# A change to a kernel

A Trainium2 kernel in raw Bass. Each change is traced through the code before it is run; then its result is given, and at the end why.

## The inputs

From the reference program:

~~~python
D_MODEL = 1024
BATCH = 1
SEQ = 512
DEPTH = 1
DEC_BATCH = 8
DEC_SEQ = 4
PAST_LEN = 2048
PAGE_SIZE = 128
SSD_HEADS = 8
SSD_HEAD_DIM = 64
SSD_INNER = SSD_HEADS * SSD_HEAD_DIM
SSD_GROUPS = 2
SSD_STATE = 128
SSD_CONV = 4
SSD_CHUNK = 128
CONV_DIM = SSD_INNER + 2 * SSD_GROUPS * SSD_STATE
ATT_HEADS = 8
ATT_HEAD_DIM = 64
ATT_INNER = ATT_HEADS * ATT_HEAD_DIM
IDX_HEADS = 8
IDX_DIM = 64
TOPK_MAX = 256
Q_BLOCK = 128
N_BUCKETS = 32
MAX_DISTANCE = 128
MEM_TOKENS = 256
MEM_HEADS = 4
MEM_HEAD_DIM = 128
MEM_INNER = MEM_HEADS * MEM_HEAD_DIM
PEER_HEADS = 8
PEER_KEYS = 128
PEER_EXPERTS = PEER_KEYS * PEER_KEYS
PEER_HALF = 128
PEER_QDIM = 2 * PEER_HALF
PEER_TOPK = 16
PEER_BLOCK = 128
MIX_WIDTH = SSD_INNER + ATT_INNER
IN_SPLITS = (SSD_INNER, CONV_DIM, SSD_HEADS, ATT_INNER, ATT_INNER, ATT_INNER, IDX_HEADS * IDX_DIM, IDX_DIM, IDX_HEADS)
IN_COLS = sum(IN_SPLITS)
ALPHA = (2.0 * DEPTH) ** 0.25
BETA = (8.0 * DEPTH) ** -0.25
LN_EPS = 1e-5
~~~

The reference program's inputs, by name, type and shape:

~~~text
x_prompt: float32 [1, 512, 1024]
mem_prompt: float32 [1, 256, 1024]
x_sample: float32 [8, 4, 1024]
cache_k: float32 [161, 128, 8, 64]
cache_v: float32 [161, 128, 8, 64]
cache_kidx: float32 [161, 128, 64]
cache_mem_k: float32 [8, 256, 4, 128]
cache_mem_v: float32 [8, 256, 4, 128]
state_ssm: float32 [8, 8, 64, 128]
state_conv: float32 [8, 3, 1024]
page_table: int32 [8, 16]
w_in: float32 [1024, 3664]
conv_w: float32 [4, 1024]
conv_b: float32 [1024]
dt_bias: float32 [8]
a_log: float32 [8]
d_skip: float32 [8]
ssd_norm_w: float32 [512]
rel_bias: float32 [32, 8]
w_out: float32 [1024, 1024]
ln1_g: float32 [1024]
ln1_b: float32 [1024]
w_cq: float32 [1024, 512]
w_ck: float32 [1024, 512]
w_cv: float32 [1024, 512]
w_co: float32 [512, 1024]
ln2_g: float32 [1024]
ln2_b: float32 [1024]
peer_wq: float32 [1024, 2048]
peer_subkeys: float32 [8, 2, 128, 128]
peer_u: float32 [16384, 1024]
peer_v: float32 [16384, 1024]
ln3_g: float32 [1024]
ln3_b: float32 [1024]
~~~

## The kernel

This version passes the check below. Parts that the changes do not touch are left out, as marked.

~~~python
import itertools
from contextlib import ExitStack
import numpy as np
import concourse.bass as bass
from concourse import mybir
F32 = mybir.dt.float32
F32R = mybir.dt.float32r
I32 = mybir.dt.int32
U32 = mybir.dt.uint32
ALU = mybir.AluOpType
ACT = mybir.ActivationFunctionType
AX_X = mybir.AxisListType.X
P = 128
D = 1024
KD = D // P
SEQ, NB, TS = 512, 8, 4
NS = NB * TS
# ... lines 18 to 20 left out
STILE = NTILE - 1
H, HD = 8, 64
CONV = 1024
NPAGE, PAGE = 16, 128
PAST = NPAGE * PAGE
NKEY = PAST + NS
NBUCKET = 32
KV_RING, KV_STEP = 12, 256
# ... lines 29 to 66 left out
class Ctx:
    def __init__(self, nc, A):
        self.nc, self.A = nc, A
        self.stack, self.sems = ExitStack(), []
        self.psum = self.stack.enter_context(nc.psum_tensor("psum", [P, 8, 512], F32))
# ... lines 72 to 74 left out
    def keep(self, stack, name, shape, side="left"):
        return stack.enter_context(self.nc.sbuf_tensor(name, shape, F32, side=side))
# ... lines 77 to 124 left out
def load_unit(c, eng, n):
    steps, pages = PAST // KV_STEP, KV_STEP // PAGE
    i, b = n // (NB // 2), n % (NB // 2)
    kind, g, q = i // (2 * steps), i // steps % 2, i % steps
# ... lines 129 to 141 left out
def unit(kind, i, b):
# ... lines 143 to 153 left out
def key_step(c, i):
# ... lines 155 to 165 left out
    for b in range(HB):
        pe.wait_ge(*arrived(c, unit(0, i, b)))
    for k in range(4):
        for b in range(HB):
            kk = kv_slot(c, unit(0, i, b)).rearrange("p (j k n) -> p k j n", j=KV_STEP // PAGE, k=4)
# ... lines 171 to 199 left out
def stage_front(c):
# ... lines 201 to 203 left out
    with ExitStack() as es:
        def sb(name, shape, dt=F32):
            return es.enter_context(nc.sbuf_tensor(name, shape, dt))
# ... lines 207 to 245 left out
        parts = c.qT[:, 0, 0:512]
# ... lines 247 to 260 left out
        names = ("const", "conv_in", "wsmall_in", "state_conv_in", "mem_in", "stT_in", "stN_in", "bias_in", "filled",
                 "emptied", "pad", "crow_st", "mem_st", "bias_st")
        f = {n: c.sem("front_" + n, n in ("const", "crow_st", "mem_st")) for n in names}
# ... lines 264 to 275 left out
        names = ("const", "q_ready", "idx_mm", "relu", "wx", "wv_mm", "w_ready", "sel_mm", "past")
        ix = {n: c.sem("sidx_" + n, n == "const") for n in names}
# ... lines 278 to 297 left out
        with nc.Block() as block:
# ... lines 299 to 375 left out
            def _(pe):
# ... lines 377 to 399 left out
                def small_rows():
                    dst = take(("smallrow",))
                    pe.wait_ge(f["emptied"], at[("small", 1)] + 1)
                    pe.wait_ge(f["const"], 16 * CONSTS)
                    for t in range(NTILE):
                        ins = nc.tensor.transpose(dst[0:rows(t), t * NSMALL:(t + 1) * NSMALL],
                                                  c.kiT[0:NSMALL, cols(t)], c.ident[0:NSMALL, 0:NSMALL])
# ... lines 407 to 419 left out
                def fold_rows(kind):
                    dst = take((kind + "sum",))
                    pe.wait_ge(f["emptied"], at[(kind, STILE)] + 1)
                    nc.tensor.matmul(dst[0:NS], c.fold[:], parts, start=True, stop=True).then_inc(f["filled"], 1)
# ... lines 424 to 428 left out
                def conv_rows(i):
                    dst = take(("crow", i))
                    pe.wait_ge(f["emptied"], at[("x", 7, 1)] + 1)
                    for j in range(4):
                        ins = nc.tensor.transpose(dst[0:NROWS, j * P:(j + 1) * P],
                                                  convin_s[:, 4 * i + j].rearrange("p b t -> p (b t)"), c.ident[:])
                    ins.then_inc(f["filled"], 1)
                def memory(j):
# ... lines 437 to 445 left out
                def memory_rows(j):
# ... lines 447 to 449 left out
                    for m in range(2):
                        ins = nc.tensor.transpose(dst[:, m * P:(m + 1) * P], src[:, m * P:(m + 1) * P], c.ident[:])
                    ins.then_inc(f["filled"], 1)
                def key_rows(j):
                    dst = take(("krow", j))
                    pe.wait_ge(f["emptied"], at[("k", min(j, 3), 1)] + 1)
                    if j < 4:
                        for t in range(STILE):
                            ins = nc.tensor.transpose(dst[:, t * P:(t + 1) * P], c.kT[:, j, cols(t)], c.ident[:])
                    else:
                        for i in range(4):
                            ins = nc.tensor.transpose(dst[0:NS, i * P:(i + 1) * P], c.kT[:, i, SEQ:NT], c.ident[:])
                    ins.then_inc(f["filled"], 1)
                def turn(t):
                    if t:
                        pe.wait_ge(s["h_ready"], t)
                    for k in range(6):
                        dst = bank[0][0:rows(t), k * P:(k + 1) * P] if k < 4 else \
                            bank[1][0:rows(t), (k - 4) * P:(k - 3) * P]
                        ins = nc.tensor.transpose(dst, xbcT[k][:, cols(t)], c.ident[:])
                    ins.then_inc(s["tr_mm"], 1)
                def sums(t):
                    n = rows(t)
                    tri, ones = (c.tri, c.ones) if t < STILE else (c.triS, c.onesS)
                    pe.wait_ge(s["a_ready"], t + 1)
                    nc.tensor.matmul(bank[5][0:n, 0:H], tri[0:n, 0:n], aN[0:n, t], start=True, stop=True)
                    nc.tensor.matmul(bank[5][0:n, H:2 * H], ones[0:n, 0:n], aN[0:n, t], start=True, stop=True)
                    for h in range(H):
                        nc.tensor.matmul(bank[2 + h // 4][0:n, (h % 4) * n:(h % 4 + 1) * n], aexp[0:n, h, 0:n],
                                         tri[0:n, 0:n], start=True, stop=True)
# ... lines 480 to 510 left out
                def turn_back(t):
                    n = rows(t)
                    pe.wait_ge(s["yn_ready"], t + 1)
                    for k in range(4):
                        ins = nc.tensor.transpose(bank[4][:, k * n:(k + 1) * n], y[0:n, k * P:(k + 1) * P],
                                                  c.ident[0:n, 0:n])
                    ins.then_inc(s["ynT_mm"], 1)
                def new_states():
                    pe.wait_ge(s["h_ready"], STILE)
                    for k in range(4):
                        ins = nc.tensor.transpose(bank[3][:, k * P:(k + 1) * P], hT[:, k * P:(k + 1) * P], c.ident[:])
                    ins.then_inc(s["ho_mm"], 1)
                    pe.wait_ge(s["xdd_ready"], NTILE)
                    for k in range(4):
                        ins = nc.tensor.matmul(bank[5][:, 64 + k * NB:64 + (k + 1) * NB],
                                               aexp64.rearrange("p h d -> p (h d)")[:, k * P:(k + 1) * P],
                                               c.bsel[:], start=True, stop=True)
# ... lines 528 to 543 left out
                def sample_index():
# ... lines 545 to 563 left out
                    for b in range(HB):
                        ins = nc.tensor.matmul(bank[4][b * HT:(b + 1) * HT, 0:2], wx.rearrange("r h t -> r (h t)"),
                                               c.bsel[:].rearrange("r (g b) -> r b g", g=2)[:, b],
# ... lines 567 to 597 left out
                memory(0)
                memory(1)
# ... lines 600 to 603 left out
                for t in range(1, STILE):
# ... lines 605 to 607 left out
                    memory(2 * t)
                    memory(2 * t + 1)
# ... lines 610 to 664 left out
            def _(act):
# ... lines 666 to 695 left out
                def partial(kind):
                    empty((kind, STILE), [(parts, slot((kind, STILE)))])
# ... lines 698 to 700 left out
                def memory(j):
# ... lines 702 to 763 left out
                act.wait_ge(f["const"], 16 * CONSTS)
# ... lines 765 to 777 left out
                memory(0)
                memory(1)
# ... lines 780 to 782 left out
                for t in range(1, STILE):
# ... lines 784 to 786 left out
                    memory(2 * t)
                    memory(2 * t + 1)
# ... lines 789 to 840 left out
            def _(dve):
# ... lines 842 to 846 left out
                dve.wait_ge(f["const"], 16 * CONSTS)
# ... lines 848 to 890 left out
                for g in range(2):
                    link(V.tensor_tensor(CTm[:, g], xbcT[6 + g][:, SEQ:NT].unsqueeze(1).to_broadcast([P, NB, NS]),
                                         c.bcol[:], ALU.mult), s["ctm"] if g else None)
# ... lines 894 to 897 left out
                for t in range(NTILE):
# ... lines 899 to 919 left out
                    tri = c.tri[0:n, 0:n] if not sample else c.triS[:]
                    link(V.tensor_tensor(Sm[0:n, :, 0:n],
                                         bank[5][0:n, 256:256 + 2 * n].rearrange("p (g i) -> p g i", g=2),
                                         tri.unsqueeze(1).to_broadcast([n, 2, n]), ALU.mult))
# ... lines 924 to 958 left out
                for b in range(NB):
                    link(V.tensor_scalar(xddm[:, b], xdd[0:NS, :], c.bsel[:, b:b + 1], None, ALU.mult),
# ... lines 961 to 969 left out
                def accumulate(t):
# ... lines 971 to 981 left out
                    link(V.tensor_tensor(own, own, c.low[:], ALU.mult))
                    link(V.tensor_tensor(own, own, c.lowneg[:], ALU.add))
                def sample_queries():
# ... lines 985 to 994 left out
                    dve.wait_ge(ix["const"], 16)
# ... lines 996 to 1049 left out
            def _(pool):
                for name in c.const:
                    pool.dma_start(c.const[name][:], A["k_" + name]).then_inc(f["const"], 16)
                pool.dma_start(c.vecs[:], A["vecs"].to_broadcast([P, NVEC])).then_inc(f["const"], 16)
                pool.dma_start(c.fold[:], A["att_const"][:, SAME_AT:SAME_AT + NS]).then_inc(f["const"], 16)
# ... lines 1055 to 1075 left out
                pool.dma_start(sel_const, A["att_const"][:, 0:NSEL]).then_inc(ix["const"], 16)
# ... lines 1077 to 1099 left out
def stage_attention(c):
# ... lines 1101 to 1108 left out
    with ExitStack() as es:
        def sb(name, shape, dt=F32):
            return es.enter_context(nc.sbuf_tensor(name, shape, dt))
# ... lines 1112 to 1145 left out
        with nc.Block() as block:
# ... lines 1147 to 1161 left out
            def _(pe):
# ... lines 1163 to 1168 left out
                def attend(t, between):
                    def turn(h):
# ... lines 1171 to 1174 left out
                        for k in range(t + 1):
                            ins = nc.tensor.transpose(bank[2 + h % 2][:, k * P:(k + 1) * P],
                                                      E[:, h % 2, k * P:(k + 1) * P], c.ident[:])
# ... lines 1178 to 1201 left out
                def turn_out(t):
                    pe.wait_ge(s["att"], t + 1)
                    pe.wait_ge(s["pt"], (t + 1) * H)
                    for k in range(4):
                        ins = nc.tensor.transpose(bank[2][:, k * P:(k + 1) * P], o[:, k * P:(k + 1) * P], c.ident[:])
# ... lines 1207 to 1228 left out
                def sample_turn(g):
# ... lines 1230 to 1232 left out
                    for q in range(5):
                        if 5 * g + q >= 2:
                            pe.wait_ge(z["pt"], 5 * g + q - 1)
                        for k in range(4 * q, min(4 * q + 4, NPAGE + 1)):
                            m = P if k < NPAGE else NS
                            ins = nc.tensor.transpose(bank[5 + (5 * g + q) % 2][0:m, (k % 4) * P:(k % 4 + 1) * P],
                                                      LS[:, g, k * P:k * P + m], c.ident[:])
                        ins.then_inc(z["tr_mm"], 1)
                def v_step(i):
# ... lines 1242 to 1244 left out
                    for b in range(HB):
                        pe.wait_ge(*arrived(c, unit(1, i, b)))
                    for j in range(UP):
                        for b in range(HB):
                            ins = nc.tensor.matmul(bank[7 - g][b * HT:(b + 1) * HT, :],
                                                   PTS[:, q * UP + j, b * HT:(b + 1) * HT],
                                                   slot(unit(1, i, b))[:, j * 512:(j + 1) * 512],
# ... lines 1252 to 1362 left out
            def _(dve):
# ... lines 1364 to 1397 left out
                def sample_threshold():
# ... lines 1399 to 1417 left out
                    link(V.tensor_tensor_scan(preS[:], c.ones[:, 0:1].to_broadcast([P, PART]), eqS[:], 0.0,
# ... lines 1419 to 1472 left out
def stage_mix_memory(c):
# ... lines 1474 to 1476 left out
    with ExitStack() as es:
        def sb(name, shape, dt=F32):
            return es.enter_context(nc.sbuf_tensor(name, shape, dt))
# ... lines 1480 to 1490 left out
        parts = sb("row_parts", [P, 2, 512])
        qparts = parts[:, 0]
# ... lines 1493 to 1508 left out
        with nc.Block() as block:
# ... lines 1510 to 1536 left out
            def _(pe):
# ... lines 1538 to 1556 left out
                def fold_mix():
                    pe.wait_ge(s["mix_part"], 1)
                    for half in range(2):
                        ins = nc.tensor.matmul(bank[half][0:NS, :], c.fold[:], parts[:, half], start=True, stop=True)
                    ins.then_inc(s["mix"], 1)
                def transpose_h(i, done):
# ... lines 1563 to 1566 left out
                    for k in range(KD):
                        ins = nc.tensor.transpose(bank[4 + k // 4][:, (k % 4) * n:(k % 4 + 1) * n],
                                                  c.h[0:n, i, k * P:(k + 1) * P], c.ident[0:n, 0:n])
# ... lines 1570 to 1624 left out
                def transpose_p(i):
                    n = rows(i)
                    pe.wait_ge(s["prob"], i + 1)
                    for h in range(MH):
                        for m in range(2):
                            ins = nc.tensor.transpose(bank[6 + m][:, h * n:(h + 1) * n],
                                                      Pm[0:n, i % 2, h, m * P:(m + 1) * P], c.ident[0:n, 0:n])
                    ins.then_inc(s["trp_mm"], 1)
                def transpose_sample():
                    pe.wait_ge(s["exp"], NTILE)
                    for m in range(2):
                        ins = nc.tensor.transpose(bank[7][:, m * P:(m + 1) * P],
                                                  Pm[:, last % 2, 0, m * P:(m + 1) * P], c.ident[:])
# ... lines 1638 to 1668 left out
                def back(i):
# ... lines 1670 to 1686 left out
                    for half in range(2):
                        ins = nc.tensor.matmul(bank[2 + half][0:NS, :], c.fold[:], parts[:, half], start=True, stop=True)
# ... lines 1689 to 1723 left out
            def _(act):
# ... lines 1725 to 1779 left out
                def row_parts(made, first, done):
                    act.wait_ge(made, 1)
                    for half in range(2):
                        ins = nc.scalar.activation(parts[:, half], bank[first + half][:], ACT.Copy)
# ... lines 1784 to 1904 left out
class Router:
# ... lines 1906 to 1914 left out
    def part(self, x, found, head, res, part):
        V, link, b = self.V, self.link, self.c.route
# ... lines 1917 to 1931 left out
    def convert(self, found, n):
        V, link, b = self.V, self.link, self.c.route
# ... lines 1934 to 1942 left out
    def pick(self, head, res):
        V, link, b, i = self.V, self.link, self.c.route, head % BATCH
        link(V.tensor_tensor(b.eq[:].rearrange("p q s n -> p (q s) n"),
                             b.abf[:, i].rearrange("p q s -> p (q s)").unsqueeze(2).to_broadcast([P, 2 * TOPK, TOPK]),
                             self.c.iota[:, 0:TOPK].unsqueeze(1).to_broadcast([P, 2 * TOPK, TOPK]), ALU.is_equal))
        link(V.tensor_tensor(b.eq[:], b.eq[:], b.i16f[:, i].unsqueeze(2).to_broadcast([P, 2, TOPK, TOPK]), ALU.mult))
        link(V.reduce_sum(res[:, 0:2, head * TOPK:(head + 1) * TOPK], b.eq[:], AX_X))
    def rows_of(self, res, first, n, out):
        V, link, b, s = self.V, self.link, self.c.route, slice(first, first + n)
# ... lines 1952 to 1954 left out
class RouteBuffers:
    def __init__(self, c, stack):
        def sb(name, shape, dt=F32):
            return stack.enter_context(c.nc.sbuf_tensor(name, shape, dt))
# ... lines 1959 to 1968 left out
GS = 4
NG = NKEYS // GS
GR = GS + 1
def score_programs(c, room):
    nc, A, bank = c.nc, c.A, c.bank
    NJ = 2 * PH
    RING = WQ_RING
    S, hH, hL = c.S, c.hH, c.hL
    sizes = (RING * KD * P, NJ * NKEYS, 2 * NT, 2 * ROUTED * NKEYS)
    ends = list(itertools.accumulate(sizes))
    part = [room[:, end - n:end] for n, end in zip(sizes, ends)]
    wq = c.wq
    sk = part[1].rearrange("p (j n) -> p j n", j=NJ)
    qp = part[2].rearrange("p (i n) -> p i n", i=2)
    S0 = part[3]
    SS = c.route.SS
    sk_in, q_mm, q_ev = c.sem("sk_in"), c.sem("rq_mm"), c.sem("rq_ev")
    wq_in = c.wq_in
# ... lines 1987 to 1992 stand in the diff
            gather_u(c, pool, k)
    def sp_scores(sp):
        for j in range(NJ):
            if j >= RING:
                sp.wait_ge(q_mm, j - RING + 1)
                sp.dma_start(wq[:, j % RING], A["wq_blk"][j]).then_inc(wq_in[j % RING], 16)
            if j == 1:
                sp.dma_start(sk[:], A["subkeysT"]).then_inc(sk_in, 16)
        for q in range(1, 4):
            sp.dma_start(c.h[q * NS:(q + 1) * NS, STILE], c.h[0:NS, STILE]).then_inc(c.h_rep, 16)
        for n in range(RAW):
            sp.dma_start(u[:, n], A["uT"][n]).then_inc(c.u_in[n], 16)
    def pe_scores(pe):
        def scores(j):
            pe.wait_ge(q_ev, j + 1)
            if j == 0:
                pe.wait_ge(sk_in, 16)
            if j >= 2:
# ... lines 2011 to 2029 left out
    def act_scores(act):
        def scores(j):
            act.wait_ge(s_mm, j + 1)
            if j == 2 * ROUTED:
                act.wait_ge(h_split, 2 * KD)
# ... lines 2035 to 2042 left out
        for j in range(NJ):
# ... lines 2044 to 2050 left out
            for n in (0,) if j == NJ - 2 else range(1, AHEAD) if j == NJ - 1 else ():
                act.wait_ge(c.u_in[n], 16)
                nc.scalar.activation(uH[:, n], u[:, n], ACT.Copy).then_inc(c.u_hi, 1)
        scores(NJ - 1)
    def dve_scores(dve):
        V = nc.vector
        for k in range(KD):
            V.tensor_copy(hH[:, k], c.hT[:, k, P:SEQ]).then_inc(h_split, 1)
            dve.wait_ge(h_split, 2 * k + 1)
            V.tensor_tensor(hL[:, k], c.hT[:, k, P:SEQ], hH[:, k].bitcast(F32), ALU.subtract).then_inc(h_split, 1)
        dve.wait_ge(h_split, 2 * KD)
        b = c.route
# ... lines 2063 to 2077 left out
            if h == BATCH - 1:
                router.convert(b.first, BATCH)
                for i in range(BATCH):
                    router.pick(i, c.res0)
                router.rows_of(c.res0, 0, 64, c.ids[:, 0:NG // 2, 0:GS])
                router.convert(b.second, BATCH)
                for i in range(BATCH):
                    router.pick(i, b.res)
                router.head(SS[:, 0], b.sample, 0, c.resS)
        dve.wait_ge(s_ev, 4 * PH)
    return pool_scores, sp_scores, pe_scores, act_scores, dve_scores
TB = 32
NTB = (SEQ - P) // TB
ND = SEQ - P
GCOL = GS * ND
UNIT = 4
U_STEP = 4
TSTEP = P // (UNIT * U_STEP)
LEAD = 4
STEP_COLS = ((2,) * 7 + (1,), (9, 4, 4, 4, 4, 3, 4, 3), (9, 5, 4, 4, 5, 4, 4, 5), (9, 3, 3, 2, 3, 3, 2, 3))
STEP_DOTS = ((0, 0, 1, 1, 1, 2, 2, 2), (13, 4, 3, 3, 3, 3, 4, 3), (8,) + (5,) * 7, (7, 6, 7, 8, 7, 7, 8, 8))
TAIL_DOTS = (3, 3, 3, 2, 2, 1)
RAW = 3
RU = 4
AHEAD = 3
RH = 4
RB = 3
RG = 5
PUNIT = P // UNIT
GATE_LEAD = 2
RA = 3
BY_DVE = UNIT // 2
STORES = 4
ACTS_BEHIND = 5
GATES_BEHIND = 7
NDOT = NG * GR
def at(r, step, base):
    return base if r is None else r * step + base
def dot_at(k):
    return (k // GS, k % GS) if k < NG * GS else (k - NG * GS, GS)
def gather_u(c, pool, k):
    g, s = dot_at(k)
    pool.wait_ge(c.ids_ready, 1 + min(k // 64, 2))
    if k >= RG:
        pool.wait_ge(c.dot_done, k - RG + 1)
# ... lines 2123 to 2125 left out
def low_u(c, dve, n):
    dve.wait_ge(c.u_hi, n + 1)
    if n >= RU:
        dve.wait_ge(c.u_mm, n - RU + 1)
    c.nc.vector.tensor_tensor(c.uL[:, n % RU], c.u[:, n % RAW], c.uH[:, n % RU].bitcast(F32),
                              ALU.subtract).then_inc(c.u_split, 1)
def stage_activate(c):
    nc, A, bank = c.nc, c.A, c.bank
    S, hH, hL = c.S, c.hH, c.hL
    with ExitStack() as es:
        def sb(name, shape, dt=F32):
            return es.enter_context(nc.sbuf_tensor(name, shape, dt))
        u, uH, uL = c.u, c.uH, c.uL
        u_in, u_hi, u_split = c.u_in, c.u_hi, c.u_split
        a = c.acts
        slot_ij = c.bcol[:].rearrange("p b n -> p (b n)").rearrange("p (u q t) -> p u q t", u=PUNIT, q=2)
        slot_g = [c.tri, c.low]
        b = c.route
        gsum = sb("gsum", [P, PH])
        hot = c.hT[:].rearrange("p k n -> p (k n)")[:, 0:RH * 2 * UNIT * P].rearrange("p (r t n) -> p r t n", r=RH, n=P)
        G = c.G[:].rearrange("p (a j t) -> p a j t", a=2, t=TB)
        c.u_mm, u_act, g_mm, g_ev = (c.sem(n) for n in ("u_mm", "u_act", "g_mm", "g_ev"))
        u_mm = c.u_mm
        a_stored, G_stored = c.a_stored, [c.sem(f"G_stored{i}") for i in range(2)]
        d_own, hot_ready, gated, distance = c.sem("act_dve"), c.sem("hot_ready"), c.sem("hot_gated"), c.sem("hot_distance")
        g_pre, g_exp, res_ready, res_mm, slots_ready = (c.sem("r_" + n) for n in (
            "g_pre", "g_exp", "res", "res_mm", "slots"))
        BUNIT = TB // UNIT
        NUNIT = ND // UNIT
        pool_scores, sp_scores, pe_scores, act_scores, dve_scores = score_programs(
            c, c.G[:])
# ... lines 2157 to 2166 stand in the diff
                    nc_, nd = STEP_COLS[p][st], STEP_DOTS[p][st]
                    routed, gates, first = st == (0 if p else 5), st == (0 if p else 7), st == 0 and p > 0
                    places = max(U_STEP, nc_)
                    if routed:
                        tile_pre(p)
                    for i in range(places):
                        if i < nc_:
                            columns(n)
                            n += 1
                        for _ in range(i * nd // places, (i + 1) * nd // places):
                            dot(k)
                            k += 1
                        if routed and i == 0:
                            gates_out(p)
                        if first and i < U_STEP:
                            late_picks(p, i)
                        if gates and i == 3:
                            tile_gates(p)
                        if first and i == 4:
                            slots_in(p)
                        if first and i >= 6:
                            for m in range((0, 2, 3)[i - 6], (2, 3, 4)[i - 6]):
                                hots(p, st, m)
                            for m in range((0, 1, 2)[i - 6], (1, 2, 4)[i - 6]):
                                unit(p, st, m)
                        if first and i >= 5:
                            route(p, st, i - 5)
                        if st and i < U_STEP:
                            if p:
# ... lines 2196 to 2201 stand in the diff
            tile_pre(STILE)
            for i, more in enumerate(TAIL_DOTS):
                columns(n)
                n += 1
                for _ in range(more):
                    dot(k)
                    k += 1
                flush(i)
                if i == 0:
# ... lines 2211 to 2216 stand in the diff
        def nothing(*_):
            return None
        with nc.Block() as block:
            @block.sync
            def _(sp):
                sp_scores(sp)
                def columns(n):
                    if n >= RAW:
                        sp.wait_ge(u_split, n - RAW + 1)
                        sp.dma_start(u[:, n % RAW], A["uT"][n]).then_inc(u_in[n % RAW], 16)
                    if n >= ACTS_BEHIND:
                        store_acts(n - ACTS_BEHIND)
                def store_acts(n):
                    sp.wait_ge(u_act, n + 1)
                    sp.dma_start(A["acts"][n], a[:, n % RA]).then_inc(a_stored[n % RA], 16)
                def store_gates(blk, i):
                    if i == 0:
                        sp.wait_ge(g_ev, (blk + 1) * BUNIT)
                    part = slice(i * (NG // STORES), (i + 1) * (NG // STORES))
                    sp.dma_start(A["gates"][part, :, blk * (GS * TB):(blk + 1) * (GS * TB)].rearrange("g p n -> p g n"),
                                 G[:, blk % 2].rearrange("p (g j) t -> p g (j t)", j=GS)[:, part]
                                 ).then_inc(G_stored[blk % 2], 16)
                def unit(p, st, i):
# ... lines 2240 to 2246 stand in the diff
                for n in range(NUNIT - GATES_BEHIND, NUNIT):
                    if n % BUNIT < STORES:
                        store_gates(n // BUNIT - 1, n % BUNIT)
                for i in range(STORES):
                    store_gates(NTB - 1, i)
                for n in range(NKEYS - ACTS_BEHIND, NKEYS):
                    store_acts(n)
                for i in range(2):
                    sp.wait_ge(G_stored[i], 16 * STORES * (NTB // 2))
                for i in range(RA):
                    sp.wait_ge(a_stored[i], 16 * len(range(i, GS, RA)))
                sp.dma_start(c.G_group[0], A["gates"][0]).then_inc(c.G_in[0], 16)
                sp.dma_start(c.a_group[0], A["acts"][0:GS].rearrange("j p t -> p j t")).then_inc(c.G_in[0], 16)
            @block.gpsimd
            def _(pool):
                pool_scores(pool)
                for k in range(2, NDOT):
                    gather_u(c, pool, k)
            @block.scalar
            def _(act):
                act_scores(act)
                def high_u(n):
                    act.wait_ge(u_in[n % RAW], 16 * (n // RAW) + 16)
# ... lines 2270 to 2278 stand in the diff
                    nc.scalar.activation(a[:, n % RA], column[n % 4][:, 0:ND], ACT.Gelu_apprx_tanh).then_inc(u_act, 1)
                def gates_out(p):
                    act.wait_ge(g_pre, p + 1)
                    nc.scalar.activation(gates_of(p), gates_of(p), ACT.Exp).then_inc(g_exp, 1)
                def slots_in(p):
                    act.wait_ge(res_mm, p)
                    nc.scalar.activation(slot_g[0][:], bank[5][:, 2 * P:3 * P], ACT.Copy)
                    nc.scalar.activation(slot_g[1][:], bank[5][:, 2 * P:3 * P], ACT.Copy, scale=-1.0)
                    nc.scalar.activation(slot_ij.rearrange("p u q t -> p q u t"),
                                         bank[5][:, 0:2 * P].rearrange("p (q u t) -> p q u t", q=2, t=UNIT),
                                         ACT.Copy).then_inc(slots_ready, 1)
                def evict(n):
                    act.wait_ge(g_mm, n + 1)
                    blk, j = n // BUNIT, n % BUNIT
                    if j == 0 and blk >= 2:
                        act.wait_ge(G_stored[blk % 2], 16 * STORES * (blk // 2))
                    nc.scalar.activation(G[:, blk % 2, :, j * UNIT:(j + 1) * UNIT],
                                         bank[2 + n % RB].rearrange("p (j t) -> p j t", t=UNIT),
                                         ACT.Copy).then_inc(g_ev, 1)
                def gate(p, n):
# ... lines 2299 to 2302 left out
                    for q in range(BY_DVE, UNIT):
                        ins = nc.scalar.activation(hot[:, h, UNIT + q], c.iota[:], ACT.Abs,
                                                   bias=slot_ij[:, k, 1, q:q + 1], scale=-1.0)
                    ins.then_inc(distance, 1)
                    act.wait_ge(hot_ready, n + 1)
                    for q in range(BY_DVE):
                        nc.scalar.activation(hot[:, h, UNIT + q], hot[:, h, UNIT + q], ACT.Copy,
                                             scale=slot_g[0][:, k * UNIT + q:k * UNIT + q + 1])
                    act.wait_ge(distance, n + 1)
                    for q in range(BY_DVE, UNIT):
                        m = k * UNIT + q
                        ins = nc.scalar.activation(hot[:, h, UNIT + q], hot[:, h, UNIT + q], ACT.Relu,
                                                   bias=slot_g[0][:, m:m + 1], scale=slot_g[1][:, m:m + 1])
                    ins.then_inc(gated, 1)
                def unit(p, st, i):
                    n = unit_of(p, st, i)
                    j = n % PUNIT
                    if n:
                        evict(n - 1)
                    for k in range(j + GATE_LEAD if j else 0, min(j + GATE_LEAD + 1, PUNIT)):
                        gate(p, n - j + k)
# ... lines 2324 to 2330 stand in the diff
                V = nc.vector
                link = Link(dve, d_own)
                router = Router(c, dve, link)
                def dot(k):
                    g, s = dot_at(k)
                    dve.wait_ge(c.ug_in[k % RG], 16 * (k // RG + 1))
                    if k == NG * GS:
                        dve.wait_ge(c.h_rep, 48)
                    if k:
                        dve.wait_ge(c.dot_done, k)
                    V.tensor_tensor_reduce(out=c.ug[:, k % RG], in0=c.ug[:, k % RG], in1=c.h[:, STILE if s == GS else 0],
                                           scale=1.0, scalar=0.0, op0=ALU.mult, op1=ALU.add,
                                           accum_out=c.dot[:, g, s:s + 1]).then_inc(c.dot_done, 1)
                def tile_pre(p):
                    gm = gates_of(p).rearrange("p (h s) -> p h s", s=TOPK)
                    n = gm.shape[1]
                    link(V.reduce_max(gsum[:, 0:n], gm, AX_X))
                    link(V.tensor_tensor(gm, gm, gsum[:, 0:n].unsqueeze(2).to_broadcast([P, n, TOPK]),
                                         ALU.subtract), g_pre)
                def tile_gates(p):
# ... lines 2351 to 2357 left out
                def late_picks(p, i):
                    if p > 1:
                        router.pick(BATCH + i, b.res)
                def hots(p, st, i):
# ... lines 2362 to 2368 left out
                    V.tensor_tensor(hot[:, n % RH, 0:made], c.iota[:].unsqueeze(1).to_broadcast([P, made, P]),
# ... lines 2370 to 2397 left out
                        router.rows_of(c.resS, 0, 2 * TOPK, c.ids[:, :, GS])
                def route(p, st, i):
                    if p == 0:
                        slot = st * U_STEP + i
                        for k in range(slot * 17 // 32, (slot + 1) * 17 // 32):
                            rest_of_first(k) if k < 9 else rest_of_second(k - 9)
                    elif p == STILE - 1:
                        rest_of_sample(st * U_STEP + i)
                    else:
                        if st == 0 and i == 2:
                            dve.wait_ge(res_mm, p)
                        if i < 3:
                            router.part(scores_of(p + 1, st), b.first, st, b.res, i)
                        elif st % BATCH == BATCH - 1:
                            router.convert(b.first, BATCH)
                        elif st >= BATCH:
                            router.pick(st - BATCH, b.res)
                        if st == PH - 1 and i == 2:
                            router.pick(BATCH - 1, b.res)
# ... lines 2417 to 2423 stand in the diff
            def _(pe):
                pe_scores(pe)
# ... lines 2426 to 2436 stand in the diff
                def slots_in(p):
                    pe.wait_ge(res_ready, p + 1)
                    for q in range(3):
                        ins = nc.tensor.transpose(bank[5][:, q * P:(q + 1) * P], b.res[:, q], c.ident[:])
                    ins.then_inc(res_mm, 1)
                def unit(p, st, i):
                    n = unit_of(p, st, i)
                    pe.wait_ge(gated, n + 1)
                    if n >= RB:
                        pe.wait_ge(g_ev, n - RB + 1)
                    for q in range(UNIT):
# ... lines 2448 to 2454 stand in the diff
    nc, A, bank = c.nc, c.A, c.bank
    with ExitStack() as es:
        def sb(name, shape, dt=F32):
            return es.enter_context(nc.sbuf_tensor(name, shape, dt))
        rows_in_G = c.G[:].rearrange("p (j n) -> p j n", n=D)
        vH, vL = sb("vH", [P, GS, D], F32R), sb("vL", [P, GS, D], F32R)
        v_rest, G_rest, a_rest = rows_in_G[:, 0:GS - 2], sb("G_rest", [P, GCOL]), sb("a_rest", [P, GS, ND])
        v = c.v_raw + [v_rest[:, j] for j in range(GS - 2)]
        G, a = [c.G_group[0], G_rest[:]], [c.a_group[0], a_rest[:]]
        wf = sb("wf", [P, 2, ND])
        wH, wL = sb("wH", [P, GS, ND], F32R), sb("wL", [P, GS, ND], F32R)
        vg = rows_in_G[:, GS - 2:GS - 2 + GR]
        idx = sb("idx_now", [P, 2, GR], U32)
        gact, gw, wnow = sb("gather_act", [P, NG, GR]), sb("gather_w", [P, NG, GR]), sb("w_now", [P, 2, GR])
        y0, yS = rows_in_G[:, GS - 2 + GR], sb("y_sample", [P, D])
        resid, out = sb("resid3", [P, D]), sb("yout", [P, NTILE, D])
        st, gb, same = sb("mv3", [P, SHARED + 1, 16]), sb("ln3", [P, 2, D]), sb("same_sum", [P, NS])
        fin = {n: c.sem("fin_" + n) for n in ("gb", "same", "tile", "sample", "pre", "sqrt", "shift", "normed", "gain",
# ... lines 2473 to 2490 left out
        with nc.Block() as block:
# ... lines 2492 to 2560 left out
            def _(act):
                def body(r, b):
                    g = at(r, 2, b)
                    for j in range(GS):
# ... lines 2565 to 2568 left out
                        if r is None and (b, j) == (0, 0):
                            nc.scalar.activation(gact[:], c.dot[:], ACT.Gelu_apprx_tanh).then_inc(gelu_done, 1)
# ... lines 2571 to 2690 left out
                                pe.wait_ge(fin["same"], 16)
                                for q in range(2):
                                    ins = nc.tensor.matmul(bank[6 + q][0:NS, :], same[:],
                                                           yS[:, q * 512:(q + 1) * 512], start=True, stop=True)
                                ins.then_inc(fin["sample"], 1)
                        return
                    for j in range(GS):
                        n = g * GS + j
                        pe.wait_ge(w_done, n + 1 + 2 * GS)
                        pe.wait_ge(v_split, n + 1 + GS)
                        for t in range(STILE - 1):
                            ins = products(n if r is None else -1, j, t)
                        ins.then_inc(v_mm, 1)
                loop(pe, body)
def build(nc, A, upto=99, dump=None):
    c = Ctx(nc, A)
    with c.stack, ExitStack() as right:
        c.ident = c.keep(c.stack, "ident", [P, P])
        c.iota = c.keep(c.stack, "iota", [P, P])
        c.tri = c.keep(c.stack, "tri", [P, P])
        c.low = c.keep(c.stack, "low", [P, P])
        c.lowneg = c.keep(c.stack, "lowneg", [P, P])
        c.ones = c.keep(c.stack, "ones", [P, P])
        c.triS = c.keep(c.stack, "triS", [NS, NS])
        c.lowS = c.keep(c.stack, "lowS", [NS, NS])
        c.lowSneg = c.keep(c.stack, "lowSneg", [NS, NS])
        c.onesS = c.keep(c.stack, "onesS", [NS, NS])
        c.bsel = c.keep(c.stack, "bsel", [NS, NB])
        c.bcol = c.keep(c.stack, "bcol", [P, NB, NS])
        c.vecs = c.keep(c.stack, "vecs", [P, NVEC])
        c.fold = c.keep(c.stack, "fold", [P, NS])
        c.const = {"ident": c.ident, "iota": c.iota, "tri": c.tri, "low": c.low, "lowneg": c.lowneg, "ones": c.ones, "triS": c.triS, "lowS": c.lowS, "lowSneg": c.lowSneg, "onesS": c.onesS, "bsel": c.bsel, "bcol": c.bcol}
        memory = ExitStack()
        c.stack.enter_context(memory)
        c.mkT, c.mv = c.keep(memory, "mkT", [P, MH, MEM]), c.keep(memory, "mv_rows", [P, 2, 512])
        c.G = c.keep(right, "Gtile", [P, KD * D], "right")
        c.w_in = [c.sem(f"w_out_in{k}", True) for k in range(KD)]
        with ExitStack() as mid:
            c.mixedT = c.keep(mid, "mixedT", [P, KD, NT])
            with ExitStack() as att:
                c.qT = c.keep(att, "qT", [P, 4, NT])
                c.kqT = c.keep(att, "kqT", [P, 8, NT])
                c.kT, c.qiT = c.kqT[:, 0:4], c.kqT[:, 4:8]
                c.kiT = c.keep(att, "kiT", [P, NT])
                c.v = c.keep(att, "v", [P, NTILE, 512])
                c.small = c.keep(att, "small", [P, NTILE, NSMALL])
                c.pt_in, c.ki_in = c.sem("page_table_in"), c.sem("ki_in")
                c.ki_in_pool = c.sem("ki_in_pool", True)
                c.swap_in, c.ki_twice = c.sem("qi_swap_in", True), c.sem("ki_twice", True)
                c.swapped = c.keep(att, "qi_swapped", [P, 4, NS])
                c.bias_rows = nc.dram_tensor("bias_rows", [P, H * 3 * P], F32, kind="Internal").ap()
                c.ptab = att.enter_context(nc.sbuf_tensor("ptab", [1, NB * NPAGE], I32))
                c.sc_last = c.keep(att, "scores_last", [P, SEQ])
                c.max8 = c.keep(att, "max8", [P, 8])
                c.scores = c.keep(att, "scores_sample", [P, 6 * P])
                listed = c.qiT.rearrange("p k n -> p (k n)")
                c.left, c.vals = listed[:, 0:PART], listed[:, PART:PART + SAMPLE_K]
                c.room = c.keep(att, "room", [P, KD * (SEQ + 3) + KD * (NB + 1) * (TS + 3)])
# ... lines 2749 to 2751 left out
                c.LS = c.keep(att, "logitsS", [P, 2, NKEY])[:]
                c.Q = c.keep(att, "Qblk", [P, 2, 4, NB // 2, H, TS])[:]
                c.key_room = c.keep(att, "key_room", [P, 1024])[:]
# ... lines 2755 to 2764 left out
                c.T_room, c.T_in = c.keep(att, "Tbias", [P, H * 2 * P]), c.sem("bias_tile_in")
# ... lines 2766 to 2772 left out
            c.h = c.keep(right, "h", [P, NTILE, D], "right")
            hTs = right.enter_context(ExitStack())
            c.hT = c.keep(hTs, "hT", [P, KD, NT], "right")
# ... lines 2776 to 2778 left out
        memory.close()
        c.res0, c.resS = c.keep(c.stack, "res_first", [P, 3, PH * TOPK]), c.keep(c.stack, "res_sample", [P, 3, 2 * TOPK])
        c.ids, c.dot = c.stack.enter_context(nc.sbuf_tensor("gather_ids", [P, NG, GR], U32)), c.keep(c.stack, "dots", [P, NG, GR])
# ... lines 2782 to 2784 left out
        c.S = c.keep(c.stack, "S", [P, STILE - 1, 2 * PH * NKEYS])
        c.acts = c.keep(c.stack, "acts", [P, RA, ND])
# ... lines 2787 to 2789 left out
        c.u_in, c.a_stored = [c.sem(f"u_in{i}") for i in range(RAW)], [c.sem(f"a_stored{i}") for i in range(RA)]
        c.u_hi, c.u_split = c.sem("u_hi"), c.sem("u_split")
        with ExitStack() as routed:
            c.route = RouteBuffers(c, routed)
            c.hH = routed.enter_context(nc.sbuf_tensor("hH", [P, KD, ND], F32R))
            c.hL = routed.enter_context(nc.sbuf_tensor("hL", [P, KD, ND], F32R))
            c.S0_last = c.hT[:].rearrange("p k n -> p (k n)")[:, KD * NT - 2 * NKEYS:KD * NT]
            c.ug = c.keep(routed, "u_gather", [P, RG, D])
            c.ug_in = [c.sem(f"ug_in{i}", True) for i in range(RG)]
            c.u = c.keep(routed, "u_raw", [P, RAW, KD, P])
            c.uH, c.uL = (routed.enter_context(nc.sbuf_tensor(n, [P, RU, KD, P], F32R)) for n in ("uH", "uL"))
# ... lines 2801 to 2803 left out
def shape_constants():
# ... lines 2805 to 2808 left out
    k = {
# ... lines 2810 to 2814 left out
        "k_ones": np.ones((P, P), f),
# ... lines 2816 to 2837 left out
    k["expand_rows"] = np.tile(np.stack([(np.arange(NS)[:, None] == ((g * half + b4) * TS + t)[None, :])
# ... lines 2839 to 2857 left out
def layouts(x):
# ... lines 2859 to 2867 left out
    out = {
# ... lines 2869 to 2871 left out
        "w_row": np.stack([chunks(cut(OFF_Z, 512)), chunks(cut(OFF_V, 512))]),
# ... lines 2873 to 2882 left out
        "ln1": np.stack([x["ln1_g"], x["ln1_b"]])[None],
        "ln2": np.stack([x["ln2_g"], x["ln2_b"]])[None],
        "ln3": np.stack([x["ln3_g"], x["ln3_b"]])[None],
# ... lines 2886 to 2928 left out
~~~

## The check

Each version is built for the chip and then run in the instruction-level simulator with its race detector on. The run must end, and the outputs must be finite and agree with the reference within bounds. A version can fail by a data race, a semaphore race, a deadlock, NaN or inf, wrong values, a read of memory that it has not written, or a refusal by the build. The simulator fills memory that was never written with NaN and refuses most reads of bytes that still belong to an earlier tile.

## Change 1, to the kernel above

~~~diff
--- before.py
+++ after.py
@@ -1987,6 +1987,7 @@
     s_mm, s_ev = c.sem("rs_mm"), c.sem("rs_ev")
     c.s_ev = s_ev
     h_split, d_own = c.sem("h_split"), c.sem("score_dve")
+    c.h_split = h_split
     u, uH, uL = c.u, c.uH, c.uL
     def pool_scores(pool):
         for k in range(2):
@@ -2157,10 +2158,12 @@
         column = [bank[i] for i in (0, 1, 6, 7)]
         def gates_of(p):
             return c.res0[:, 2] if p == 0 else b.res[:, 2] if p < STILE else c.resS[:, 2]
-        def steps(columns, dot, tile_pre, gates_out, late_picks, tile_gates, slots_in, hots, unit, route, flush):
+        def steps(columns, dot, tile_pre, gates_out, late_picks, tile_gates, slots_in, hots, unit, route, flush,
+                  place_end):
             n = k = 0
             for n in range(LEAD):
                 columns(n)
+                place_end(n)
             n = LEAD
             for p in range(STILE):
                 for st in range(TSTEP):
@@ -2196,6 +2199,8 @@
                                 hots(p, st, i)
                                 unit(p, st, i)
                             route(p, st, i)
+                        if i < nc_:
+                            place_end(n - 1)
                     if st == 0 and p == 0:
                         for i in range(U_STEP):
                             route(p, st, i)
@@ -2211,6 +2216,7 @@
                     gates_out(STILE)
                 if i == 1:
                     tile_gates(STILE)
+                place_end(n - 1)
             assert n == NKEYS and k == NDOT
         def unit_of(p, st, i):
             return ((p - 1) * TSTEP + st) * U_STEP + i
@@ -2240,7 +2246,7 @@
                     n = unit_of(p, st, i) - GATES_BEHIND
                     if n >= BUNIT and n % BUNIT < STORES:
                         store_gates(n // BUNIT - 1, n % BUNIT)
-                steps(columns, *[nothing] * 7, unit, nothing, nothing)
+                steps(columns, *[nothing] * 7, unit, nothing, nothing, nothing)
                 sp.wait_ge(res_ready, STILE)
                 for j in range(2):
                     sp.dma_start(c.v_raw[j], A["v_rows"][j]).then_inc(c.v_in[j], 16)
@@ -2270,9 +2276,10 @@
                     if n >= RU:
                         act.wait_ge(u_mm, n - RU + 1)
                     nc.scalar.activation(uH[:, n % RU], u[:, n % RAW], ACT.Copy).then_inc(u_hi, 1)
-                def columns(n):
+                def next_high(n):
                     if n + AHEAD < NKEYS:
                         high_u(n + AHEAD)
+                def columns(n):
                     act.wait_ge(u_mm, n + 1)
                     if n >= RA:
                         act.wait_ge(a_stored[n % RA], 16 * (n // RA))
@@ -2324,7 +2331,8 @@
                 def flush(i):
                     if i == 0:
                         evict(NUNIT - 1)
-                steps(columns, nothing, nothing, gates_out, nothing, nothing, slots_in, nothing, unit, nothing, flush)
+                steps(columns, nothing, nothing, gates_out, nothing, nothing, slots_in, nothing, unit, nothing, flush,
+                      next_high)
             @block.vector
             def _(dve):
                 dve_scores(dve)
@@ -2417,7 +2425,8 @@
                 def columns(n):
                     if n >= AHEAD + 3:
                         low_u(c, dve, n)
-                steps(columns, dot, tile_pre, nothing, late_picks, tile_gates, nothing, hots, nothing, route, nothing)
+                steps(columns, dot, tile_pre, nothing, late_picks, tile_gates, nothing, hots, nothing, route, nothing,
+                      nothing)
                 dve.wait_ge(c.dot_done, NDOT)
                 dve.wait_ge(res_ready, STILE + 1)
             @block.tensor
@@ -2426,11 +2435,15 @@
                 def columns(n):
                     if n == 2:
                         pe.wait_ge(c.s_ev, 4 * PH)
-                    pe.wait_ge(u_split, n + 1)
+                    pe.wait_ge(u_hi, n + 1)
+                    if n == 0:
+                        pe.wait_ge(c.h_split, 2 * KD)
                     if n >= 4:
                         pe.wait_ge(u_act, n - 3)
-                    parts = [(w, x, d) for d in range(KD) for w, x in ((uH, hH), (uH, hL), (uL, hH))]
+                    parts = [(uH, x, d) for d in range(KD) for x in (hH, hL)] + [(uL, hH, d) for d in range(KD)]
                     for m, (w, x, d) in enumerate(parts):
+                        if m == 2 * KD:
+                            pe.wait_ge(u_split, n + 1)
                         ins = nc.tensor.matmul(column[n % 4][:, 0:ND], w[:, n % RU, d], x[:, d], start=m == 0,
                                                stop=m == len(parts) - 1)
                     ins.then_inc(u_mm, 1)
@@ -2448,7 +2461,8 @@
                         ins = nc.tensor.matmul(bank[2 + n % RB].rearrange("p (j t) -> p t j", t=UNIT)[:, q],
                                                hot[:, n % RH, q], hot[:, n % RH, UNIT + q], start=True, stop=True)
                     ins.then_inc(g_mm, 1)
-                steps(columns, nothing, nothing, nothing, nothing, nothing, slots_in, nothing, unit, nothing, nothing)
+                steps(columns, nothing, nothing, nothing, nothing, nothing, slots_in, nothing, unit, nothing, nothing,
+                      nothing)
 FINAL = (0, 1, STILE, 2, 3)
 SHARED = 2
 def stage_experts(c):
~~~

### Trace

1. The diff, hunk by hunk.
 - `score_programs`: `c.h_split = h_split` publishes an existing semaphore.
 - `steps`: a twelfth callback `place_end`. It is called after each lead column, at the end of each place with `i < nc_`, and at the end of each tail turn.
 - sync, vector and tensor pass `nothing` for it.
 - scalar: `high_u(n + AHEAD)` leaves `columns` and becomes `next_high`, passed as `place_end`. It touches `uH`, `u`, `u_in`, `u_mm` and `u_hi`.
 - tensor: `columns` waits `u_hi` at n+1, and for n = 0 `h_split` at 16. The products are reordered to 16 with `uH` and then 8 with `uL`; `u_split` is waited at m = 16.

2. Call arity. `steps` now has 12 parameters. Sync passes columns, seven `nothing`, unit and three `nothing`: 12. Scalar ends `unit, nothing, flush, next_high`: 12. Vector and tensor also have 12, with `hots`, `route` and `unit` at their former places. `next_high` is defined before its use. The build has nothing to object to here.

3. Does PE read operands early? `uH[:, n % RU]` is written by `high_u(n)` with `then_inc(u_hi, 1)`, and by `act_scores` for n = 0, 1, 2. The ScalarE queue is strict FIFO, and the increments hang on the activations themselves, so u_hi = n+1 covers column n. `hH` and `hL` are written by 16 VectorE instructions, each incrementing `h_split`; `pe.wait_ge(c.h_split, 2 * KD)` requires all 16. `uL` is first read at m = 16, after `pe.wait_ge(u_split, n + 1)`. All three operands are covered.

4. Is anything overwritten while it is read? `high_u(n)` waits `u_mm` at n-3, that is, column n-4 complete, before reusing slot n % 4 of `uH`. `low_u` does the same for `uL`. SP reloads `u[:, n % RAW]` after `u_split` n-2, so `low_u(n-3)` has read it, and that itself followed `u_hi`. Matmuls complete in program order, so the increment on the last product covers all 24. No overwrite is loose.

5. The PSUM sum. `start` is only at m = 0 and `stop` at m = 23, all into `column[n % 4]`, with the same 24 terms as before. Other groups issued by PE are not placed between them, since the loop is contiguous. The Trainium skill (PSUM) says the first matmul clears the bits and the rest add; that order is kept. Only the rounding order changes.

6. Start-up without a ready `high_u(3)`. ACT `columns(0)` now waits u_mm ≥ 1 before `high_u(3)`. PE column 0 needs u_hi 1, available from the three highs of `act_scores`, and h_split 16 and u_split 1, both from VectorE. Then `high_u(3)` needs SP's load of column 3, gated by u_split 1. Where `low_u(0..5)` stand on VectorE is left out. `low_u(5)` needs u_hi 6 after ACT column 2, hence PE column 2, which needs `s_ev`; the lines incrementing `s_ev` are left out. No cycle appears in the printed lines.

7. SP against ACT. ACT `columns(n)` with n ≥ 3 waits for the store of n-3, issued in SP `columns(n+2)` after u_split n, which needs u_hi n from `place_end(n-4)`. That lies earlier on ACT, so this loop is open.

8. ACT against VectorE within a place. The move puts `high_u(c+3)` after `unit` of the place holding column c. While ACT is in `unit` there, the last high is `high_u(c+2)`, from `place_end(c-1)`, so u_hi = c+3. VectorE's `columns(n)` calls `low_u(n)`, which begins `dve.wait_ge(c.u_hi, n + 1)`. VectorE can therefore get past columns(c+2) and no further. Does `unit` need VectorE beyond that?

9. In `unit`, for j > 0, k runs over `range(j + GATE_LEAD, ...)`, so unit n calls `gate(p, n+2)`. That contains `act.wait_ge(hot_ready, n + 1)` for its own argument: `hots` of two units later must be done. The start of `hots` is left out. Its visible slot is `hot[:, n % RH, 0:made]`, and `steps` calls `hots(p, st, i)` with the same arguments as `unit`, explicitly putting unit 1's `hots` ahead at i = 6. The printed schedule thus reads as one unit per call with no inner lead.

10. Tile p = 1, st = 0, nine places, columns 19..27. At i = 8, c = 27, ACT does units 2 and 3, hence gates 4 and 5. Their `hots` are in st = 1 at i = 0 and 1, after VectorE columns 28 and 29. `low_u(29)` needs u_hi 30, from `high_u(29)` at `place_end(26)`, already done. In st ≥ 1 of p = 1, nc_ is 3 or 4 and places = 4, so two units later is two places and at most two columns later. This tile runs.

11. Tile p = 2 has `(9, 5, 4, 4, 5, 4, 4, 5)`. Columns: lead 0..3, p = 0 takes 15 (4..18), p = 1 takes 35 (19..53), st = 0 takes 54..62, st = 1 takes 63..67, st = 2 starts at 68. With nc_ = 5, `places = max(4, 5)` is 5, but units occur only at i = 0..3.

12. At st = 1, i = 2: c = 65, and unit = (8+1)·4+2 = 38, j = 6, so `gate` takes unit 40 and waits hot_ready ≥ 41. Unit 40's `hots` is (2, 2, 0), which VectorE reaches after columns 66 (i = 3), 67 (i = 4, no unit) and 68 (st = 2, i = 0): three columns on. `low_u(68)` waits u_hi ≥ 69.

13. Who raises u_hi to 69? Only `high_u(68)`, in `next_high(65)`, at the end of the place in which ACT sits in `unit`. The highest so far is `high_u(67)` from `place_end(64)`, giving 68. ACT waits for VectorE's `hots`, and VectorE waits for ACT's `high_u`. Before the change `columns(65)` issued `high_u(68)` ahead of `unit`, just enough.

14. Could another engine free it? `u_hi` is incremented only on ScalarE, and `hot_ready` waits for the one-hot products that VectorE builds. PE and SP raise neither. The cycle depends on program order in two queues, so timing does not matter.

15. Weighing. Operand readiness, slot reuse and the PSUM group hold. The certain fault is the cycle at tile 2, step 1, place 2, met on every schedule unless the unseen head of `hots` runs a unit ahead. The forecast is a hang.

Verdict before the run: it deadlocks (chance of passing: 12 in 100).

### Result

The version deadlocked.

~~~text
DeadlockException: Deadlock detected!
simulate(): machine quiescent with 9 timeline(s) still parked — deadlock:
  Core 0: DVE waits for ACT, ACT waits for DVE.
  The program has branches, so an instruction said to be still to come may never run.
  Core 0: DVE is stuck at I-16187 (EventSemaphore, just before kernel.py:2131): u_hi (Sem158) is 68 and must be >= 69. ACT I-13466 (Activation, kernel.py:2278) would add 1, but comes 5 instructions after I-13459, where ACT is stuck; 59 more instructions would add to it.
  Core 0: ACT is stuck at I-13459 (Activation, kernel.py:2316): hot_ready (Sem173) is 40 and must be >= 41. DVE I-16193 (TensorTensor, kernel.py:2377) would add 1, but comes 5 instructions after I-16187, where DVE is stuck; 55 more instructions would add to it.
  Core 0: SP is stuck at I-11373 (DMACopy, kernel.py:2232): u_split (Sem159) is 68 and must be >= 69. DVE I-16188 (TensorTensor, kernel.py:2131) would add 1, but comes 1 instruction after I-16187, where DVE is stuck; 59 more instructions would add to it.
  Core 0: PE is stuck at I-19617 (EventSemaphore, just before kernel.py:2447): u_hi (Sem158) is 68 and must be >= 69. ACT I-13466 (Activation, kernel.py:2278) would add 1, but comes 5 instructions after I-13459, where ACT is stuck; 59 more instructions would add to it.
  Core 0: PL is stuck at I-11975
~~~

## Trying a fix

Steps 12 and 13 found this cycle: DVE holds at `u_hi` 68 of 69, ACT at `hot_ready` 40 of 41. A repair must put `hots` ahead of `low_u` in a place; moving VectorE's callback to `place_end` keeps the late `high_u`.

~~~diff
--- before.py
+++ after.py
@@ -2426,6 +2426,6 @@
                     if n >= AHEAD + 3:
                         low_u(c, dve, n)
-                steps(columns, dot, tile_pre, nothing, late_picks, tile_gates, nothing, hots, nothing, route, nothing,
-                      nothing)
+                steps(nothing, dot, tile_pre, nothing, late_picks, tile_gates, nothing, hots, nothing, route, nothing,
+                      columns)
                 dve.wait_ge(c.dot_done, NDOT)
                 dve.wait_ge(res_ready, STILE + 1)
~~~

At column 65, unit 40's `hots` then needs only `low_u(67)`, hence u_hi 68, already raised. Two extra columns is the most between a unit and the `hots` it needs, so other places hold too. The new risk is a later `u_split`: PE, ACT and SP now wait behind `hots`, dots and routing of that place. The printed waits there reach back to earlier places; the left-out head of `hots` is likely the same. Chance of passing: 83 in 100.

The patched version passed the check.

The run confirms that the printed waits hold with `low_u` behind `hots`; the patched version was not run on a chip. The patch cures the fault and gives up the early `low_u`, which now stands behind its place's dots, `hots` and routing. "A repair must put `hots` ahead of `low_u`" is false: issuing `high_u` ahead of `unit` breaks the cycle too. The forecast on the head of `hots` was a guess.

## Why change 1 failed

The rule comes from the code: on an in-order queue a wait must not stand ahead of the increment that its partner needs to satisfy it. Before the change `high_u(n + AHEAD)` stood at the head of ScalarE's `columns`, ahead of `unit`, with exactly enough lead. A chip would hang too: the Trainium skill (TensorE) gives ScalarE and VectorE strict FIFO queues, and its page on hangs names unsatisfiable waits as a cause.

The trace in hindsight. The forecast was right, and steps 11 to 13 decided it. Step 9 overgeneralises: "for j > 0" it has unit n call `gate(p, n+2)`, but with `PUNIT` 32 the range is empty at j = 30 and 31; j = 6 is unaffected. Step 9 also rested on the left-out head of `hots`; the result settles that doubt, since `hot_ready` stood at 40 while VectorE was held before column 68. Step 7 is too general at both ends: for n = 3 the increment comes from `high_u(2)`'s activation in `act_scores`, not from a `place_end`, and the stores that columns 126 and 127 wait for are issued in SP's closing loop over `store_acts`, not in `columns(n+2)`; the cycle does not run through either. Step 6 left open the place of `low_u(0..5)` and the `s_ev` increments; the run got past start-up, and the patched version ran to the end.

To carry over. When a producer's issue is moved later in an in-order queue, find how far the other engine must advance before it can satisfy each wait the producer now stands behind, at the place where that distance is largest (here a step with more columns than units), and compare that with the remaining lead.
